# A change to a kernel

A Trainium2 kernel in raw Bass for eight cores. Each change is traced through the code before it is run; then its result is given, and at the end why.

## The inputs

From the reference program:

~~~python
D_MODEL = 2048
BATCH = 32
SEQ = 256
DEPTH = 2
DEC_BATCH = 4
DEC_SEQ = 1024
PAST_LEN = 256
GRID_W = 64
N_BRANCH = 4
BRANCH_W = D_MODEL // 2
QK_NOPE = 128
QK_ROPE = 64
V_HEAD = 128
N_HEADS = BRANCH_W // V_HEAD
Q_LORA = 512
KV_LORA = 256
ROPE_BASE = 10000.0
Q_BLOCK = 128
SHORT_K = 3
POOL_WINDOWS = (2, 4, 8, 16)
POOL_GROUPS = 4
POOL_GW = BRANCH_W // POOL_GROUPS
CONF_K = 31
EPS = 1e-6
SEG_SIZES = (Q_LORA, KV_LORA + QK_ROPE, BRANCH_W,
             BRANCH_W, BRANCH_W, BRANCH_W, BRANCH_W,
             BRANCH_W, BRANCH_W,
             2 * BRANCH_W, BRANCH_W,
             N_BRANCH * D_MODEL)
IN_COLS = Q_LORA + KV_LORA + QK_ROPE + 10 * BRANCH_W + N_BRANCH * D_MODEL
kernel_name = "hybrid_mla_conv_pool_conformer_diffusion_step"
def setup_inputs(seed: int = 0) -> dict:
    key = jax.random.key(seed)
    ks = jax.random.split(key, 26)
    f32 = jnp.float32
    nrm = lambda k, shape, s: jax.random.normal(k, shape, f32) * s
    D, W = D_MODEL, BRANCH_W
    return {
        'x_prompt': nrm(ks[0], (BATCH, SEQ, D), 1.0),
        'x_sample': nrm(ks[1], (DEC_BATCH, DEC_SEQ, D), 1.0),
        'cache_kv': nrm(ks[2], (DEC_BATCH, DEPTH, PAST_LEN, KV_LORA + QK_ROPE), 1.0),
        'c': nrm(ks[3], (DEC_BATCH, D), 1.0),
        'c_ctx': nrm(ks[4], (D,), 1.0),
        'w_ada': nrm(ks[5], (DEPTH, D, 3 * D), 0.5 * D ** -0.5),
        'b_ada': nrm(ks[6], (DEPTH, 3 * D), 0.02),
        'norm_w': 1.0 + nrm(ks[7], (DEPTH, D), 0.05),
        'w_in': nrm(ks[8], (DEPTH, D, IN_COLS), D ** -0.5),
        'q_norm_w': 1.0 + nrm(ks[9], (DEPTH, Q_LORA), 0.05),
        'w_qb': nrm(ks[10], (DEPTH, Q_LORA, N_HEADS * (QK_NOPE + QK_ROPE)), Q_LORA ** -0.5),
        'kv_norm_w': 1.0 + nrm(ks[11], (DEPTH, KV_LORA), 0.05),
        'w_kvb': nrm(ks[12], (DEPTH, KV_LORA, N_HEADS * (QK_NOPE + V_HEAD)), KV_LORA ** -0.5),
        'conv3_w': nrm(ks[13], (DEPTH, SHORT_K, W), SHORT_K ** -0.5),
        'conv3_b': nrm(ks[14], (DEPTH, W), 0.02),
        'pool_w': nrm(ks[15], (DEPTH, POOL_GROUPS, POOL_GW, POOL_GW), POOL_GW ** -0.5),
        'pool_scale': 1.0 + nrm(ks[16], (DEPTH, W), 0.05),
        'dw_w': nrm(ks[17], (DEPTH, CONF_K, W), CONF_K ** -0.5),
        'dw_b': nrm(ks[18], (DEPTH, W), 0.02),
        'cln_w': 1.0 + nrm(ks[19], (DEPTH, W), 0.05),
        'cln_b': nrm(ks[20], (DEPTH, W), 0.02),
        'w_bproj': nrm(ks[21], (DEPTH, N_BRANCH, W, D), W ** -0.5),
        'w_out': nrm(ks[22], (DEPTH, D, D), D ** -0.5),
        'final_norm_w': 1.0 + nrm(ks[23], (D,), 0.05),
    }
~~~

## The kernel

This version passes the check below. Parts that the changes do not touch are left out, as marked.

~~~python
import contextlib
import numpy as np
import concourse.bass as bass
import concourse.mybir as mybir
from concourse.bass_utils import run_bass_kernel_spmd
F32, BF16 = mybir.dt.float32, mybir.dt.bfloat16
AF = mybir.ActivationFunctionType
ALU = mybir.AluOpType
AX = mybir.AxisListType
D = 2048
W = 1024
EPS = 1e-6
# ... lines 13 to 19 left out
NBLK = _b
NCOPY = NBLK + 58
PAD = 16
# ... lines 23 to 29 stand in the diff
TG = (1024, 512)
ORDER = ((0, 0), (0, 1), (1, 0), (1, 1))
SC = 192.0 ** -0.5
KB = 1024
# ... lines 34 to 38 left out
        self.at = {}
        self.plan = plan.get(name, {}) if plan else None
    def up(self, key, by=1):
        assert key not in self.at, (self.name, key)
        self.n += by
        self.at[key] = self.n
        return self.sem, by
# ... lines 46 to 53 left out
    def wait_ge(self, sig, key):
        v = sig.value(key)
        if self.had.get(sig.name, 0) < v:
            self.h.wait_ge(sig.sem, v)
            self.had[sig.name] = v
# ... lines 59 to 62 left out
def build_program(plan=None):
    nc = bass.Bass("TRN2", target_bir_lowering=False)
    di = lambda n, s, dt=F32: nc.dram_tensor(n, s, dt, kind="ExternalInput").ap()
# ... lines 66 to 68 left out
    condT = di("condT", [128, 32])
# ... lines 70 to 73 left out
    w_qb = di("w_qb", [2, 3, 128, 4 * 512])
    w_kvb = di("w_kvb", [2, 2, 128, 2 * 1024])
    pool_w = di("pool_w", [2, 128, 8 * 256])
    w_bproj = di("w_bproj", [2, 16, 2, 128, 16 * 128])
# ... lines 78 to 83 stand in the diff
    rope = di("rope", [2, 128, 1024])
    invcs = [di("invc0", [1, 256]), di("invc1", [1, 128])]
    kmask = di("kmask", [4, 1280], BF16)
    qsel = di("qsel", [4, 8 * 1024], BF16)
    flag = di("flag", [128, 1])
# ... lines 89 to 94 stand in the diff
        ones_t = sb("ones_t", [128, 128])
        identb = sb("identb", [128, 128], BF16)
        id2 = sb("id2", [2, 2])
        pvs = [sb(f"pv{l}", [128, NPV]) for l in range(2)]
        cond_f = sb("cond_f", [128, 32])
        cond_b = sb("cond_b", [128, 32], BF16)
        modT = [sb(f"modT{l}", [128, 96]) for l in range(2)]
# ... lines 102 to 107 stand in the diff
        ssum = sb("ssum", [128, 8])
        icT = sb("icT", [128, 256])
        ASZ = 201 * KB
        arena = sb("arena", [128, ASZ // 4])
        psum = es.enter_context(nc.psum_tensor("psum", [128, 8 * 512], F32))
        ones, ident2 = ones_t[:], id2[:]
        S = lambda n: Signal(nc, es, n, plan)
        pe_tile, act_tile, dve_tile = S("pe_tile"), S("act_tile"), S("dve_tile")
# ... lines 116 to 122 stand in the diff
        d_mask = [S(f"d_mask{i}") for i in range(2)]
        d_cache = [S(f"d_cache{i}") for i in range(3)]
        d_kvo = [S(f"d_kvo{i}") for i in range(3)]
        d_invc = S("d_invc")
        d_res = [S(f"d_res{i}") for i in range(12)]
        d_yo = [S(f"d_yo{i}") for i in range(8)]
        d_fx = [S(f"d_fx{i}") for i in range(8)]
        d_fy = [S(f"d_fy{i}") for i in range(8)]
        d_last = S("d_last")
        pe, act, dve, pool, sp = (Engine(h) for h in (nc.tensor, nc.scalar, nc.vector, nc.gpsimd, nc.sync))
        HT, YA, YB, YC, YD, WR, SCR = (k * KB for k in (0, 32, 48, 64, 80, 96, 140))
        YS = (YA, YB, YC, YD)
        def vw(off, dt, n, p0=0, parts=128):
            if dt == BF16:
                return arena[p0:p0 + parts, off // 4:(off + 2 * n) // 4].bitcast(BF16)
            return arena[p0:p0 + parts, off // 4:off // 4 + n]
        def ch(off, dt, n, c, t0=0, t1=None, p0=0, parts=128):
            t1 = n if t1 is None else t1
# ... lines 141 to 144 left out
        def pcol(l, name, i):
            return pvs[l][:, PV[name] + i:PV[name] + i + 1]
# ... lines 147 to 160 left out
        GS = [G(0), G(1)]
# ... lines 162 to 181 left out
        y_v = lambda g, b, c, *t: ch(YS[b], BF16, TG[g], c, *t)
        hT_v = lambda g, k, *t: ch(HT, BF16, 1024, k, *t) if g == 0 else ch((YA if k < 8 else YD) + 8 * KB, BF16, 512, k % 8, *t)
        def PT_v(g, buf, k0, k1, t0, t1):
            n = GS[g].QB * 128
            if k0 >= 8:
                v = vw(SCR + 52 * KB + 512 + buf * 2 * KB, BF16, 2 * n).rearrange("p (k q) -> p k q", q=n)
                return v[:, k0 - 8:k1 - 8, t0:t1]
            nk = min(8, GS[g].nkt)
# ... lines 190 to 202 stand in the diff
        bgs_v = lambda c, t0, t1: vw(SCR + 32 * KB + (c % 2) * 4 * KB + t0 * 4, F32, t1 - t0)
        gbs_v = lambda c, t0, t1: vw(SCR + 40 * KB + (c % 2) * 4 * KB + t0 * 4, F32, t1 - t0)
        cgs_v = lambda t0, t1: vw(SCR + 48 * KB + t0 * 4, F32, t1 - t0)
# ... lines 206 to 235 left out
        def padv(off, gs, d, th=None):
            v = vw(off, F32, gs.NWP).rearrange("p (s l) -> p s l", s=gs.nseq)
            if th is None:
                return v[:, :, PAD + d:PAD + d + 256]
            return v[:, 2 * th:2 * th + 2, PAD + d:PAD + d + 256]
        def hv(ap):
            return ap.rearrange("p (s l) -> p s l", s=2)
        def sv(ap, gs):
            return ap.rearrange("p (s l) -> p s l", s=gs.nseq)
        def bk(b, n0=0, n1=512, parts=128, nb=1):
            return psum[0:parts, b * 512 + n0:b * 512 + n1]
        def bkb(b, n):
            return psum[:, b * 512:(b + 1) * 512].bitcast(BF16)[:, 0:n]
        bank_of, worder, w_last = {}, [], {}
# ... lines 250 to 271 left out
        def ada_tick(l, g, n):
            return ADA_STEPS[n] if (l, g) == (0, 0) else None
# ... lines 274 to 285 left out
        def pe_program():
# ... lines 287 to 290 left out
            def claim(key, sig, freed):
                b = pos[0]
                pos[0] = (b + 1) % 8
                if ring[b] is not None:
                    pe.wait_ge(ring[b][0], ring[b][1])
                ring[b] = (sig, freed)
                bank_of[key] = b
                return b
# ... lines 299 to 312 left out
            def group(out, pairs, key):
                for i, (a, b) in enumerate(pairs):
                    ins = t.matmul(out, lhsT=a, rhs=b, start=(i == 0), stop=(i == len(pairs) - 1))
                ins.then_inc(*pe_tile.up(key))
            def proj(l, g, name, c, th, eng, freed=None, M=128):
                key = (l, g, name, c, th)
                wkey = ("kpe", l, g) if name == "kpe" else ("win", l, g, WBLK[name] + c)
                n = wt(wkey)
                wv = wslot(n)[:, 0:16 * M].rearrange("p (k m) -> p k m", k=16)
                sig = act_tile if eng == "act" else dve_tile
                b = claim(key, sig, freed or key)
                group(bk(b, parts=M), [(wv[:, k, :], hT_v(g, k, th * 512, th * 512 + 512)) for k in range(16)], key)
                w_last[n] = key
# ... lines 326 to 337 left out
            def ada_turn(la, nb, i):
                key = ("adat", la, nb)
                b = claim(key, dve_tile, key)
                pe.wait_ge(dve_tile, ("ada", la, nb))
                for j in range(4):
                    ins = t.matmul(bk(b, j * 2, j * 2 + 2), lhsT=brow_v(i)[:, j * 128:(j + 1) * 128], rhs=ident2, start=True, stop=True)
                ins.then_inc(*pe_tile.up(key))
# ... lines 345 to 441 left out
            def attention(l, g):
# ... lines 443 to 451 left out
                def scores(i):
# ... lines 453 to 456 left out
                    for k0 in range(0, Lk, 512):
# ... lines 458 to 460 left out
                        ins = t.matmul(o, lhsT=qTp_v(g, h, q0, q0 + 128, 0, kp), rhs=kpT_v(kb0 + k0, kb0 + k0 + m, 0, kp), start=False, stop=True)
                    ins.then_inc(*pe_tile.up(key))
                def turn(i):
                    pe.wait_ge(dve_tile, (l, g, "pn", i))
                    for k8 in range(0, nkt, 8):
# ... lines 466 to 468 left out
                        for j in range(n8):
                            ins = t.transpose(bkb(b, n8 * 128)[:, j * 128:(j + 1) * 128], P_v(i, Lk)[:, (k8 + j) * 128:(k8 + j + 1) * 128], identb[:])
# ... lines 471 to 486 left out
                for i in range(n_it + 4):
# ... lines 488 to 490 left out
                        values(i - 4)
                    if 0 <= i - 2 < n_it:
# ... lines 493 to 522 stand in the diff
                for th in range(gs.NH):
                    pe.wait_ge(dve_tile, (l, g, "ls2", 7, th))
                    key = (l, g, "l1", th)
# ... lines 526 to 542 left out
            def branch_c(l, g):
                gs = GS[g]
                def stage1(name, c):
                    for th in range(gs.NH):
                        proj(l, g, name, c, th, "act")
                def stage3(gi):
# ... lines 549 to 551 left out
                    for dc in range(2):
                        for th in range(gs.NH):
                            sl = (th * 512, th * 512 + 512)
# ... lines 555 to 652 left out
        def act_program():
            a = act.h
            def own():
                act.wait_all(act_tile)
            def evict(out, key, func=AF.Copy, scale=1.0, parts=128, n=512, done=None):
                act.wait_ge(pe_tile, key)
                a.activation(out=out, in_=bk(bank_of[key], 0, n, parts), func=func, scale=scale).then_inc(*act_tile.up(done or key))
# ... lines 660 to 758 left out
            def attention(l, g):
# ... lines 760 to 765 left out
                for i in range(n_it + 3):
# ... lines 767 to 774 left out
                    if 0 <= j < n_it:
# ... lines 776 to 778 left out
                        if prev >= 0:
                            act.wait_ge(pe_tile, (l, g, "po", prev))
                        act.wait_ge(pe_tile, key)
                        n8 = min(8, nkt)
                        qi = it[j][4]
                        a.activation(out=PT_v(g, buf, 0, n8, qi * 128, qi * 128 + 128), in_=bkb(bank_of[key], n8 * 128).rearrange("p (k q) -> p k q", k=n8),
# ... lines 785 to 823 stand in the diff
                    act.wait_ge(pe_tile, (l, g, "l1", th))
                    a.activation(out=mean_v(th), in_=bk(bank_of[(l, g, "l1", th)]), func=AF.Copy, scale=1.0 / W).then_inc(*act_tile.up((l, g, "mean", th)))
                    act.wait_ge(dve_tile, (l, g, "var", th))
                    a.activation(out=rstd_v(th), in_=rstd_v(th), func=AF.Sqrt, bias=epsT[:], scale=1.0).then_inc(*act_tile.up((l, g, "sd", th)))
# ... lines 828 to 866 left out
                def stage1(c):
                    if c >= 3:
                        act.wait_ge(dve_tile, (l, g, "pooled", c - 3))
                    for th in range(gs.NH):
                        evict(hv_pad(bufA_o(c), gs, th), (l, g, "xp", c, th), sp_in=True)
                def stage2(gi):
                    if gi >= 1:
                        act.wait_ge(dve_tile, (l, g, "pw", gi * 2 - 1, gs.NH - 1))
                    for cc in range(2):
                        for th in range(gs.NH):
                            evict(gcs_v(g, cc, th * 512, th * 512 + 512), (l, g, "gc", gi * 2 + cc, th), AF.Silu)
                def hv_pad(off, gs_, th):
                    return padv(off, gs_, 0, th)
                def evict(out, key, func=AF.Copy, sp_in=False):
                    act.wait_ge(pe_tile, key)
                    src = bk(bank_of[key])
                    a.activation(out=out, in_=hv(src) if sp_in else src, func=func).then_inc(*act_tile.up(key))
# ... lines 884 to 947 left out
        def dve_program():
            d = dve.h
            def own():
                dve.wait_all(dve_tile)
            def tt_(out, x, y, op, key):
                d.tensor_tensor(out=out, in0=x, in1=y, op=op).then_inc(*dve_tile.up(key))
            def evict(out, key, scale=None, parts=128, n=512):
                dve.wait_ge(pe_tile, key)
                src = bk(bank_of[key], 0, n, parts)
                if scale is None:
                    d.tensor_copy(out=out, in_=src).then_inc(*dve_tile.up(key))
                else:
                    d.tensor_scalar(out=out, in0=src, scalar1=scale, scalar2=None, op0=ALU.mult).then_inc(*dve_tile.up(key))
            def ada_row(la, nb, i):
                key = ("ada", la, nb)
                dve.wait_ge(pe_tile, key + (3,))
                if 2 <= i < 8:
                    dve.wait_ge(pe_tile, ("adat", 0, ADA_FIRST[i - 2]))
                d.tensor_copy(out=brow_v(i), in_=bk(bank_of[key], parts=2)).then_inc(*dve_tile.up(key))
            def ada_col(la, nb):
                key = ("adat", la, nb)
                dve.wait_ge(pe_tile, key)
                tt_(modT[la][:, nb * 8:nb * 8 + 8], bk(bank_of[key], 0, 8), baT[la][:, nb * 8:nb * 8 + 8], ALU.add, key)
                if 4 <= nb < 8:
                    own()
                    q = nb - 4
                    mv = modT[la][:].rearrange("p (c j) -> p j c", j=2)
                    for cnd in range(2):
                        d.scalar_tensor_tensor(out=amod[la][:, cnd * 16 + 4 * q:cnd * 16 + 4 * q + 4], in0=mv[:, cnd, 16 + 4 * q:20 + 4 * q], scalar=1.0,
                                               in1=pvs[la][:, PV["normw"] + 4 * q:PV["normw"] + 4 * q + 4], op0=ALU.add, op1=ALU.mult).then_inc(
                            *dve_tile.up(("am", la, cnd, q)))
                    dve_tile.at[("mod", la, q)] = dve_tile.n
# ... lines 980 to 1120 left out
            def attention(l, g):
# ... lines 1122 to 1127 left out
                for i in range(n_it + 5):
                    if i < n_it:
                        dve.wait_ge(pe_tile, (l, g, "S", i))
# ... lines 1131 to 1136 left out
                    if 0 <= j < n_it:
                        qbase, kb0, h, b0, qi = it[j]
                        if qi == gs.QB - 1:
                            nq, t0 = gs.QB * 128, qbase + b0 * 128
                            key = (l, g, "po", j)
                            dve.wait_ge(pe_tile, key)
                            yv = y_v(g, 0, h, t0, t0 + nq)
# ... lines 1144 to 1152 left out
                    if 0 <= j < n_it and nkt > 8:
# ... lines 1154 to 1156 left out
                        if prev >= 0:
                            dve.wait_ge(pe_tile, (l, g, "po", prev))
                        dve.wait_ge(pe_tile, key)
                        d.tensor_copy(out=PT_v(g, (j // gs.QB) % 2, 8, nkt, qi * 128, qi * 128 + 128),
                                      in_=bkb(bank_of[key], (nkt - 8) * 128).rearrange("p (k q) -> p k q", k=nkt - 8)).then_inc(*dve_tile.up((l, g, "pc", j, 8)))
                dve_tile.at[(l, g, "attend")] = dve_tile.n
            def halo(off, gs):
                v = vw(off, F32, gs.NWP).rearrange("p (s l) -> p s l", s=gs.nseq)
                ns = gs.nseq
                d.tensor_scalar(out=v[:, 0:ns - 1, PAD + 256:PAD + 256 + PAD], in0=v[:, 1:ns, PAD:PAD + PAD], scalar1=flagT[:], scalar2=None, op0=ALU.mult)
                return d.tensor_scalar(out=v[:, 1:ns, 0:PAD], in0=v[:, 0:ns - 1, 256:256 + PAD], scalar1=flagT[:], scalar2=None, op0=ALU.mult)
            def branch_d(l, g):
# ... lines 1169 to 1229 stand in the diff
                    dve.wait_ge(act_tile, (l, g, "mean", th))
                    dve.wait_ge(pe_tile, (l, g, "l2", th))
                    tt_(rstd, mean, mean, ALU.mult, (l, g, "m2", th))
                    own()
                    d.scalar_tensor_tensor(out=rstd, in0=bk(bank_of[(l, g, "l2", th)]), scalar=1.0 / W, in1=rstd, op0=ALU.mult, op1=ALU.subtract).then_inc(
# ... lines 1235 to 1237 left out
            def ln_apply(l, g, c):
                gs = GS[g]
                for th in range(gs.NH):
# ... lines 1241 to 1254 stand in the diff
                dve.wait_ge(pe_tile, (l, g, "l2", gs.NH - 1))
                d.memset(vw(cxp_o, F32, gs.NWP), 0.0).then_inc(*dve_tile.up((l, g, "cxz")))
                for c in range(8):
                    ad = ada_tick(l, g, 8 + c)
# ... lines 1259 to 1275 left out
                    av = sv(acc, gs)
# ... lines 1277 to 1312 left out
                    dve.wait_ge(act_tile, (l, g, "xp", c, gs.NH - 1))
# ... lines 1314 to 1407 left out
            def final(m):
                k, th = m // 2, m % 2
                dve.wait_ge(d_fx[m % 8], m)
                xv = fx_v(m)
# ... lines 1412 to 1418 stand in the diff
                    k, th = m % 16, m // 16
                    if k == 0:
# ... lines 1421 to 1463 left out
        def sp_program():
# ... lines 1465 to 1478 left out
            def low_rank(l, g):
# ... lines 1480 to 1499 left out
                for c in range(2):
                    for th in range(gs.NH):
                        sp.wait_ge(dve_tile, (l, g, "kn", c, th))
                    s.dma_start(out=kv_os[g][l, c * 128:(c + 1) * 128, :], in_=ckv_v(g, c)).then_inc(*d_kvo[c].up((l, g), 16))
            def invc_load(l, g):
                n = 64 * GS[g].nseq
                if (l, g) != ORDER[0]:
                    sp.wait_ge(dve_tile, ORDER[ORDER.index((l, g)) - 1] + ("ydone",))
                s.dma_start(out=icT[:, 0:n], in_=bass.AP(invcs[g].tensor, 0, [[0, 128], [1, n]])).then_inc(*d_invc.up((l, g), 16))
            def final_load(m):
                k, th = m // 2, m % 2
                if m >= 8:
                    sp.wait_ge(d_fy[m % 8], m - 8)
                sp.wait_ge(d_yo[m % 8], (1, 0, m))
                s.dma_start(out=fx_v(m), in_=part(scr[1][0], k, th)).then_inc(*d_fx[m % 8].up(m, 16))
# ... lines 1515 to 1520 stand in the diff
                N = 16 * gs.NH
                xs = xin[g] if l == 0 else scr[0][g]
                sp.wait_ge(pe_tile, (l, g, "mbp", 15, gs.NH - 1, 2))
                sp.wait_ge(dve_tile, (l, g, "mg", 15, gs.NH - 1))
                def res_load(n):
                    if n >= 12:
                        sp.wait_ge(dve_tile, (l, g, "o", n - 12))
                    if l == 1:
                        sp.wait_ge(d_yo[n % 8], (0, g, n))
                    s.dma_start(out=xres_v(n), in_=part(xs, n // gs.NH, n % gs.NH)).then_inc(*d_res[n % 12].up((l, g, n), 16))
# ... lines 1531 to 1535 left out
                for n in range(N):
                    if n + 8 < N:
                        res_load(n + 8)
                    if (l, g) != (1, 1):
                        sp.wait_ge(dve_tile, (l, g, "o", n))
                        s.dma_start(out=part(scr[l][g], n // gs.NH, n % gs.NH), in_=yo_v(l, g, n)).then_inc(*d_yo[n % 8].up((l, g, n), 16))
                    if NX:
                        for m in norm_pieces(nxt, n):
                            if m + 6 < NX:
                                norm_load(*nxt, m + 6)
# ... lines 1546 to 1552 stand in the diff
            for l, g in ORDER:
                low_rank(l, g)
                invc_load(l, g)
                if (l, g) == (1, 1):
                    for th in range(2):
# ... lines 1558 to 1567 stand in the diff
                        if j >= 4:
                            sp.wait_ge(dve_tile, (0, 1, "nadd", max(1, j - 4)))
                        s.dma_start(out=nsq_v(j), in_=part(xin[1], j, 0)).then_inc(*d_xs[j % 4].up(j, 16))
                if (l, g) == (0, 1):
                    sp.wait_ge(pe_tile, (l, g, "po", len(GS[g].items) - 1))
                    for th in range(2):
                        sp.wait_ge(dve_tile, (0, 0, "rsr", th))
# ... lines 1575 to 1577 left out
            for n in range(16):
                sp.wait_ge(dve_tile, ("fz", n))
                s.dma_start(out=part(youts[1], n, 0), in_=yo_v(1, 1, n)).then_inc(*d_last.up(n, 16))
            sp.wait_ge(d_last, 15)
            for m in range(24, 32):
                sp.wait_ge(d_fy[m % 8], m)
            for l, g in ORDER:
                for c in range(3):
                    sp.wait_ge(d_kvo[c], (l, g))
        pe_program()
        pool_program()
# ... lines 1589 to 1595 stand in the diff
    build_program()
    return build_program(build_program.plan)
def _rope_tables(identity):
# ... lines 1599 to 1634 left out
def _pvec(norm_w, q_norm_w, kv_norm_w, conv3_w, conv3_b, pool_scale, dw_w, dw_b, cln_w, cln_b):
    out = np.zeros((2, 128, NPV), np.float32)
    fm = lambda v: np.ascontiguousarray(v.reshape(-1, 128).T)
    for l in range(2):
        o = out[l]
        o[:, PV["normw"]:PV["normw"] + 16] = fm(norm_w[l])
        o[:, PV["qnw"]:PV["qnw"] + 4] = fm(q_norm_w[l])
        o[:, PV["kvnw"]:PV["kvnw"] + 2] = fm(kv_norm_w[l])
# ... lines 1643 to 1653 stand in the diff
def _rows(w):
    l, r, c = w.shape
    return np.ascontiguousarray(w.reshape(l, r // 128, 128, c).transpose(0, 2, 1, 3)).reshape(l, 128, (r // 128) * c)
# ... lines 1657 to 1666 left out
def kernel(x_prompt, x_sample, cache_kv, c, c_ctx, w_ada, b_ada, norm_w, w_in, q_norm_w, w_qb, kv_norm_w, w_kvb,
           conv3_w, conv3_b, pool_w, pool_scale, dw_w, dw_b, cln_w, cln_b, w_bproj, w_out, final_norm_w):
    A = lambda v: np.ascontiguousarray(np.asarray(v, dtype=np.float32))
# ... lines 1670 to 1673 left out
    eye = np.eye(128, dtype=np.float32)
# ... lines 1675 to 1677 left out
        qsel[r_, :, r_ * 256:(r_ + 1) * 256] = 1.0
    qsel = qsel.reshape(4, 8192).astype(mybir.dt.np(BF16))
# ... lines 1680 to 1685 stand in the diff
    km_s, km_p = _kmask(False), _kmask(True)
    g0_prompts = {i: list(range(8 + 4 * (i - 4), 12 + 4 * (i - 4))) for i in range(4, 8)}
# ... lines 1688 to 1721 left out
~~~

## The check

Each version is built for the chip and then run in the instruction-level simulator with its race detector on. The run must end, and the outputs must be finite and agree with the reference within bounds. A version can fail by a data race, a semaphore race, a deadlock, NaN or inf, wrong values, a read of memory that it has not written, or a refusal by the build. The simulator fills memory that was never written with NaN and refuses most reads of bytes that still belong to an earlier tile. The race detector takes semaphore waits and drains, with what follows from them, as order. Queue order serves between TensorE's matmuls and transposes, except in the row-tile case below; on another engine it does not order a compute instruction's write after an earlier compute instruction's read, whatever the distance. It also counts as data races, when nothing orders them, two engines on one PSUM bank and 32-partition quadrant, reads included; two matmuls from different row tiles of one tiling mode into one bank and quadrant; and two Pool instructions in which different Q7 cores both read or both write the same 16 partitions, the cores being counted from each operand's start partition. A wait on an engine's compute instruction covers its earlier compute instructions. Most reads of SBUF or PSUM bytes last written under another tensor's name are refused, padding included.

## Change 1, to the kernel above

~~~diff
--- before.py
+++ after.py
@@ -23,7 +23,7 @@
 PV = {}
 _o = 0
 for _n, _w in (("normw", 16), ("qnw", 4), ("kvnw", 2), ("c3w", 24), ("c3b", 8), ("pscale", 8),
-               ("dww", 248), ("dwb", 8), ("clnw", 8), ("clnb", 8)):
+               ("dwb", 8), ("clnw", 8), ("clnb", 8)):
     PV[_n] = _o
     _o += _w
 NPV = _o
@@ -78,6 +78,8 @@
     w_out = di("w_out", [2, 16, 128, 16 * 128])
     pvec = di("pvec", [2, 128, NPV])
     fnw = di("fnw", [128, 16])
+    ctap = di("ctap", [2, 8, 128, 320])
+    cmask = di("cmask", [128, 16])
     consts = di("consts", [128, 128])
     eye = di("eye", [128, 128], BF16)
     eye2 = di("eye2", [2, 2])
@@ -89,6 +91,8 @@
     youts = [do("y0", [D, TG[0]]), do("y1", [D, TG[1]])]
     kv_os = [do("kv_o0", [2, 320, TG[0]]), do("kv_o1", [2, 320, TG[1]])]
     scr = [[nc.dram_tensor(f"scr{l}_{g}", [D, TG[g]], F32, kind="Internal").ap() for g in range(2)] for l in range(2)]
+    conv_u = [[nc.dram_tensor(f"conv_u{l}_{g}", [8, 128 * TG[g]], BF16, kind="Internal").ap() for g in range(2)] for l in range(2)]
+    conv_y = [[nc.dram_tensor(f"conv_y{l}_{g}", [8, 128 * TG[g]], F32, kind="Internal").ap() for g in range(2)] for l in range(2)]
     wcopy = [nc.dram_tensor(f"wcopy{l}", [NCOPY, 128, 2048], BF16, kind="Internal").ap() for l in range(2)]
     with contextlib.ExitStack() as es:
         sb = lambda n, s, dt=F32: es.enter_context(nc.sbuf_tensor(n, s, dt))
@@ -102,6 +106,7 @@
         baT = [sb(f"baT{l}", [128, 96]) for l in range(2)]
         amod = [sb(f"amod{l}", [128, 32]) for l in range(2)]
         fnwT = sb("fnwT", [128, 16])
+        maskT = sb("maskT", [128, 16])
         epsT = sb("epsT", [128, 1])
         flagT = sb("flagT", [128, 1])
         smax = sb("smax", [128, 8])
@@ -116,7 +121,10 @@
         NW = 11
         w_in_slot = [S(f"w_slot{i}") for i in range(NW)]
         w_copied = [S(f"w_copied{i}") for i in range(NW)]
-        d_const = [S(f"d_const{i}") for i in range(10)]
+        d_const = [S(f"d_const{i}") for i in range(11)]
+        d_tap, d_uo, d_xt = S("d_tap"), S("d_uo"), S("d_xt")
+        d_co = [S(f"d_co{i}") for i in range(2)]
+        d_vv = [S(f"d_vv{i}") for i in range(2)]
         d_x = [S(f"d_x{i}") for i in range(16)]
         d_xs = [S(f"d_xs{i}") for i in range(4)]
         d_rope = [S(f"d_rope{i}") for i in range(2)]
@@ -190,13 +198,17 @@
             v = vw(YD + buf * nk * n * 2, BF16, nk * n).rearrange("p (k q) -> p k q", q=n)
             return v[:, k0:k1, t0:t1]
         vv_v = lambda g, c, *t: ch(SCR, F32, TG[g], c, *t)
-        up_o = lambda i: YB + i * 4608
-        upb_o = lambda i: YB + 9216 + i * 2304
-        dg_v = lambda i, k: vw(YC + i * 6 * KB + k * 256, BF16, 128)
-        sgb_v = lambda i, t0, t1: vw(SCR + 32 * KB + (i % 2) * 4 * KB + t0 * 4, F32, t1 - t0)
+        bank_v = lambda c, i: vw(YB + (c % 2) * 10 * KB + i * 256, BF16, 128)
+        bank_all = lambda c: vw(YB + (c % 2) * 10 * KB, BF16, 5120).rearrange("p (k m j) -> p k m j", m=16, j=8)
+        u_v = lambda gs: vw(YC + 4 * KB, BF16, gs.T).rearrange("p (e a) -> p e a", e=8)
+        xt_v = lambda gs: vw(YC + 6 * KB, BF16, gs.T).rearrange("p (s a) -> p s a", s=8)
+        xp_v = lambda gs, c: vw(YC + 8 * KB + (c % 2) * 2304, BF16, 8 * gs.nseq * 36).rearrange("p (s q a) -> p s q a", s=8, q=gs.nseq)
+        tap_v = lambda: vw(YC + 12800, F32, 320)
+        yt_v = lambda c, th: vw(SCR + 48 * KB + (c % 2) * 4 * KB + th * 2 * KB, F32, 512)
+        sgb_v = lambda t0, t1: vw(SCR + 32 * KB + t0 * 4, F32, t1 - t0)
         lsum_v = lambda k, th: vw(SCR + 40 * KB + (k * 2 + th) * 2 * KB, F32, 512)
-        lsq_v = lambda n: vw(SCR + 48 * KB + (n % 4) * 2 * KB, F32, 512)
-        brow_v = lambda i: vw(SCR + (i % 2) * 2 * KB if i < 8 else YB + 14 * KB, F32, 512, 0, 2)
+        lsq_v = lambda n: vw(SCR + 36 * KB + (n % 2) * 2 * KB, F32, 512)
+        brow_v = lambda i: vw(SCR + (i % 2) * 2 * KB if i < 8 else YC + 14 * KB if i < 16 else YB + 14 * KB, F32, 512, 0, 2)
         mean_v = lambda th: vw(YC + th * 4 * KB, F32, 512)
         rstd_v = lambda th: vw(YC + th * 4 * KB + 2 * KB, F32, 512)
         lt_v = lambda n: vw(YC + 8 * KB + (n % 2) * 2 * KB, F32, 512)
@@ -493,30 +505,38 @@
                         turn(i - 2)
             def branch_d(l, g):
                 gs = GS[g]
-                def stage1(c):
-                    a = ada_tick(l, g, c)
+                def gate(c):
+                    for th in range(gs.NH):
+                        proj(l, g, "gd", c, th, "act")
+                def conv(c):
+                    pe.wait_ge(dve_tile, (l, g, "xp", c))
+                    pe.wait_ge(dve_tile, (l, g, "bank", c))
+                    A = gs.T // 8
+                    for th in range(gs.NH):
+                        key = (l, g, "cv", c, th)
+                        b = claim(key, act_tile, key)
+                        for j in range(512 // A):
+                            sub = th * (512 // A) + j
+                            out = bk(b, j * A, j * A + A).rearrange("p (q a) -> p q a", q=gs.nseq)
+                            for k in range(5):
+                                ins = t.matmul(out, lhsT=bank_v(c, sub * 5 + k), rhs=xp_v(gs, c)[:, sub, :, k:k + 32], start=(k == 0), stop=(k == 4))
+                        ins.then_inc(*pe_tile.up(key))
+                for k in range(10):
+                    a = ada_tick(l, g, k) if k < 8 else None
                     if a:
                         ada(*a)
-                    for th in range(gs.NH):
-                        proj(l, g, "glub", c, th, "act")
-                    for th in range(gs.NH):
-                        proj(l, g, "glua", c, th, "dve")
-                    for th in range(gs.NH):
-                        proj(l, g, "gd", c, th, "act")
+                    if k < 8:
+                        for name in ("glub", "glua"):
+                            for th in range(gs.NH):
+                                proj(l, g, name, k, th, "act" if name == "glub" else "dve")
+                    if k == 9:
+                        gate(6)
+                    if k >= 2:
+                        conv(k - 2)
+                    if k >= 3:
+                        gate(k - 3 if k < 9 else 7)
                     if a:
-                        ada_turn(*a, 8 + c)
-                def stage2(c):
-                    pe.wait_ge(act_tile, (l, g, "dg", c))
-                    u = vw(upb_o(c % 2), BF16, gs.NWP).rearrange("p (s l) -> p s l", s=gs.nseq)
-                    for th in range(gs.NH):
-                        key = (l, g, "cv", c, th)
-                        b = claim(key, act_tile, (l, g, "lsq", c, th))
-                        group(hv(bk(b)), [(dg_v(c % 2, k), u[:, 2 * th:2 * th + 2, PAD + k - 15:PAD + k - 15 + 256]) for k in range(24)], key)
-                stage1(0)
-                for c in range(8):
-                    if c + 1 < 8:
-                        stage1(c + 1)
-                    stage2(c)
+                        ada_turn(*a, 8 + k)
                 b_units(l, g, 0, ("bg",))
                 b_units(l, g, 1, ("bg",))
                 b_units(l, g, 0, ("gb", "cg"))
@@ -785,39 +805,41 @@
                                      func=AF.Copy).then_inc(*act_tile.up((l, g, "pc", j, 0)))
             def branch_d(l, g):
                 gs = GS[g]
-                def stage1(c):
+                def gate(c):
+                    for th in range(gs.NH):
+                        evict(y_v(g, 3, c, th * 512, th * 512 + 512), (l, g, "gd", c, th), AF.Silu)
+                def conv(c):
                     if c >= 2:
-                        act.wait_ge(dve_tile, (l, g, "glua", c - 2, gs.NH - 1))
-                    for th in range(gs.NH):
-                        evict(sgb_v(c, th * 512, th * 512 + 512), (l, g, "glub", c, th), AF.Sigmoid)
-                    for th in range(gs.NH):
-                        evict(y_v(g, 3, c, th * 512, th * 512 + 512), (l, g, "gd", c, th), AF.Silu)
-                    act.wait_ge(dve_tile, (l, g, "halo", c))
-                    if c >= 2:
-                        act.wait_ge(pe_tile, (l, g, "cv", c - 2, gs.NH - 1))
-                    a.activation(out=vw(upb_o(c % 2), BF16, gs.NWP), in_=vw(up_o(c % 2), F32, gs.NWP), func=AF.Copy).then_inc(*act_tile.up((l, g, "upb", c)))
-                    for k in range(24):
-                        ins = a.activation(out=dg_v(c % 2, k), in_=identb[:], func=AF.Copy, scale=pcol(l, "dww", c * 31 + k))
-                    ins.then_inc(*act_tile.up((l, g, "dg", c)))
-                def stage2(c):
-                    for th in range(gs.NH):
-                        key = (l, g, "cv", c, th)
-                        act.wait_ge(dve_tile, (l, g, "tap", c, th, 30))
-                        a.activation(out=vv_v(g, c, th * 512, th * 512 + 512), in_=bk(bank_of[key]), func=AF.Identity, bias=pcol(l, "dwb", c)).then_inc(
-                            *act_tile.up(key))
+                        act.wait_ge(d_co[c % 2], (l, g, c - 2))
+                    for th in range(gs.NH):
+                        evict(yt_v(c, th), (l, g, "cv", c, th))
+                def squares(c):
+                    act.wait_ge(d_vv[c % 2], (l, g, c))
+                    for th in range(gs.NH):
                         n = c * gs.NH + th
-                        if n >= 4:
-                            act.wait_ge(dve_tile, (l, g, "lsn", n - 4))
-                        a.activation(out=lsq_v(n), in_=bk(bank_of[key]), func=AF.Square, bias=pcol(l, "dwb", c)).then_inc(*act_tile.up((l, g, "lsq", c, th)))
+                        if c >= 1 and (c - 1) * gs.NH + th >= gs.NH + 1 or gs.NH == 1 and c >= 3:
+                            act.wait_ge(dve_tile, (l, g, "lsn", n - 2))
+                        a.activation(out=lsq_v(n) if c > 0 else lsum_v(1, th), in_=vv_v(g, c, th * 512, th * 512 + 512), func=AF.Square,
+                                     bias=pcol(l, "dwb", c)).then_inc(*act_tile.up((l, g, "lsq", c, th)))
                 act.wait_ge(dve_tile, (l, g, "attend"))
                 act.wait_ge(pe_tile, (l, g, "po", len(gs.items) - 1))
                 own()
-                stage1(0)
-                for c in range(8):
-                    if c + 1 < 8:
-                        stage1(c + 1)
-                    stage2(c)
+                for k in range(10):
+                    if k < 8:
+                        if k >= 1:
+                            act.wait_ge(dve_tile, (l, g, "glua", k - 1, gs.NH - 1))
+                        for th in range(gs.NH):
+                            evict(sgb_v(th * 512, th * 512 + 512), (l, g, "glub", k, th), AF.Sigmoid)
+                    if k == 9:
+                        gate(6)
+                    if k >= 2:
+                        conv(k - 2)
+                    if k >= 3:
+                        gate(k - 3 if k < 9 else 7)
+                        squares(k - 3)
+                squares(7)
                 own()
+                act.wait_ge(dve_tile, (l, g, "ls2", 7, gs.NH - 1))
                 b_gate(l, g, 0)
                 b_gate(l, g, 1)
                 for th in range(gs.NH):
@@ -1169,61 +1191,69 @@
                 gs = GS[g]
                 dve.wait_ge(pe_tile, (l, g, "po", len(gs.items) - 1))
                 for i in range(2):
-                    d.memset(vw(up_o(i), F32, gs.NWP), 0.0).then_inc(*dve_tile.up((l, g, "uz", i)))
-                def stage1(c):
-                    ad = ada_tick(l, g, c)
-                    if ad:
-                        ada_row(*ad, 8 + c)
-                    if (l, g) == (1, 1):
-                        for m in range(4 * c, 4 * c + 4):
-                            final(m)
-                    own()
-                    if c >= 2:
-                        dve.wait_ge(act_tile, (l, g, "upb", c - 2))
+                    d.memset(vw(YC + 8 * KB + i * 2304, BF16, 8 * gs.nseq * 36), 0.0).then_inc(*dve_tile.up((l, g, "xz", i)))
+                def product(c):
+                    if c >= 1:
+                        dve.wait_ge(d_uo, (l, g, c - 1))
+                    A = 64
                     for th in range(gs.NH):
                         key = (l, g, "glua", c, th)
                         dve.wait_ge(pe_tile, key)
                         dve.wait_ge(act_tile, (l, g, "glub", c, th))
-                        tt_(padv(up_o(c % 2), gs, 0, th), hv(bk(bank_of[key])), hv(sgb_v(c, th * 512, th * 512 + 512)), ALU.mult, key)
+                        out = u_v(gs)[:, :, th * A:(th + 1) * A].rearrange("p e a -> p a e")
+                        tt_(out, bk(bank_of[key]).rearrange("p (a e) -> p a e", e=8), sgb_v(th * 512, th * 512 + 512).rearrange("p (a e) -> p a e", e=8), ALU.mult, key)
+                def padded(c):
+                    if c >= 2:
+                        dve.wait_ge(pe_tile, (l, g, "cv", c - 2, gs.NH - 1))
+                    dve.wait_ge(d_xt, (l, g, c))
+                    v = xp_v(gs, c)
+                    own()
+                    d.tensor_copy(out=v[:, :, :, 2:34], in_=xt_v(gs).rearrange("p s (q a) -> p s q a", q=gs.nseq)).then_inc(*dve_tile.up((l, g, "xc_", c)))
                     if gs.GEN:
                         own()
-                        halo(up_o(c % 2), gs).then_inc(*dve_tile.up((l, g, "halo", c)))
+                        for q in range(3):
+                            d.tensor_scalar(out=v[:, :, q, 34:36], in0=v[:, :, q + 1, 2:4], scalar1=flagT[:], scalar2=None, op0=ALU.mult)
+                            ins = d.tensor_scalar(out=v[:, :, q + 1, 0:2], in0=v[:, :, q, 32:34], scalar1=flagT[:], scalar2=None, op0=ALU.mult)
+                        ins.then_inc(*dve_tile.up((l, g, "xp", c)))
                     else:
-                        dve_tile.at[(l, g, "halo", c)] = dve_tile.n
-                    if ad:
-                        ada_col(*ad)
-                def stage2(c):
-                    own()
-                    for th in range(gs.NH):
-                        key = (l, g, "cv", c, th)
-                        dve.wait_ge(pe_tile, key)
-                        av = hv(bk(bank_of[key]))
-                        for k in range(24, 31):
-                            d.scalar_tensor_tensor(out=av, in0=padv(up_o(c % 2), gs, k - 15, th), scalar=pcol(l, "dww", c * 31 + k), in1=av,
-                                                   op0=ALU.mult, op1=ALU.add).then_inc(*dve_tile.up((l, g, "tap", c, th, k)))
-                            own()
+                        dve_tile.at[(l, g, "xp", c)] = dve_tile.n
+                def matrices(c):
+                    if c >= 2:
+                        dve.wait_ge(pe_tile, (l, g, "cv", c - 2, gs.NH - 1))
+                    dve.wait_ge(d_tap, (l, g, c))
+                    d.tensor_tensor(out=bank_all(c), in0=tap_v().rearrange("p (k j) -> p k j", j=8).unsqueeze(2).to_broadcast([128, 40, 16, 8]),
+                                    in1=maskT[:].unsqueeze(1).unsqueeze(3).to_broadcast([128, 40, 16, 8]), op=ALU.mult).then_inc(*dve_tile.up((l, g, "bank", c)))
                 def sums(c):
                     for th in range(gs.NH):
                         sl = (th * 512, th * 512 + 512)
                         dve.wait_ge(act_tile, (l, g, "lsq", c, th))
                         s1, s2, n = lsum_v(0, th), lsum_v(1, th), c * gs.NH + th
-                        if c == 1:
+                        if c == 0:
+                            d.tensor_scalar(out=s1, in0=vv_v(g, 0, *sl), scalar1=pcol(l, "dwb", 0), scalar2=None, op0=ALU.add).then_inc(*dve_tile.up((l, g, "ls1", c, th)))
+                            dve_tile.at[(l, g, "ls2", c, th)] = dve_tile.n
+                        else:
                             own()
-                            tt_(s1, vv_v(g, 0, *sl), vv_v(g, 1, *sl), ALU.add, (l, g, "ls1", c, th))
-                            tt_(s2, lsq_v(th), lsq_v(n), ALU.add, (l, g, "ls2", c, th))
-                            dve_tile.at[(l, g, "lsn", th)] = dve_tile.n
-                        elif c > 1:
-                            own()
-                            tt_(s1, s1, vv_v(g, c, *sl), ALU.add, (l, g, "ls1", c, th))
+                            d.scalar_tensor_tensor(out=s1, in0=vv_v(g, c, *sl), scalar=pcol(l, "dwb", c), in1=s1, op0=ALU.add, op1=ALU.add).then_inc(
+                                *dve_tile.up((l, g, "ls1", c, th)))
                             tt_(s2, s2, lsq_v(n), ALU.add, (l, g, "ls2", c, th))
                         dve_tile.at[(l, g, "lsn", n)] = dve_tile.n
-                stage1(0)
-                for c in range(8):
-                    if c + 1 < 8:
-                        stage1(c + 1)
-                    stage2(c)
-                    if c >= 1:
-                        sums(c - 1)
+                for k in range(10):
+                    ad = ada_tick(l, g, k) if k < 8 else None
+                    if ad:
+                        ada_row(*ad, 8 + k)
+                    if (l, g) == (1, 1) and k < 8:
+                        for m in range(4 * k, 4 * k + 4):
+                            final(m)
+                    if k < 8:
+                        product(k)
+                    if 1 <= k < 9:
+                        matrices(k - 1)
+                        padded(k - 1)
+                    if ad:
+                        ada_col(*ad)
+                    if k >= 4:
+                        sums(k - 4)
+                sums(6)
                 sums(7)
                 for th in range(gs.NH):
                     mean, rstd = mean_v(th), rstd_v(th)
@@ -1241,14 +1271,17 @@
                     n = c * gs.NH + th
                     sl = (th * 512, th * 512 + 512)
                     own()
-                    tt_(lt_v(n), vv_v(g, c, *sl), mean_v(th), ALU.subtract, (l, g, "lc", c, th))
+                    d.scalar_tensor_tensor(out=lt_v(n), in0=vv_v(g, c, *sl), scalar=pcol(l, "dwb", c), in1=mean_v(th), op0=ALU.add, op1=ALU.subtract).then_inc(
+                        *dve_tile.up((l, g, "lc", c, th)))
                     own()
                     tt_(lt_v(n), lt_v(n), rstd_v(th), ALU.mult, (l, g, "lx", c, th))
                 for th in range(gs.NH):
                     n = c * gs.NH + th
                     sl = (th * 512, th * 512 + 512)
                     dve.wait_ge(act_tile, (l, g, "ls", c, th))
-                    tt_(y_v(g, 3, c, *sl), lt_v(n), y_v(g, 3, c, *sl), ALU.mult, (l, g, "yd", c, th))
+                    E = 8 // gs.NH
+                    yv = y_v(g, 3, c).rearrange("p (a e) -> p e a", e=8)[:, th * E:th * E + E, :]
+                    tt_(yv, lt_v(n).rearrange("p (e a) -> p e a", e=E), yv, ALU.mult, (l, g, "yd", c, th))
             def branch_b(l, g):
                 gs = GS[g]
                 own()
@@ -1412,7 +1445,7 @@
                 d.scalar_tensor_tensor(out=xv, in0=xv, scalar=fnwT[:, k:k + 1], in1=rs_v(th * 512, th * 512 + 512), op0=ALU.mult, op1=ALU.mult).then_inc(
                     *dve_tile.up(("fy", m)))
             d.memset(epsT[:], EPS).then_inc(*dve_tile.up("eps"))
-            for k in range(10):
+            for k in range(11):
                 dve.wait_ge(d_const[k], "c")
             def first_adds(m0, m1):
                 for m in range(m0, m1):
@@ -1515,6 +1548,39 @@
             def final_store(m):
                 sp.wait_ge(dve_tile, ("fy", m))
                 s.dma_start(out=part(youts[0], m // 2, m % 2), in_=fx_v(m)).then_inc(*d_fy[m % 8].up(m, 16))
+            def branch_d(l, g):
+                gs = GS[g]
+                A, R_ = gs.T // 8, 128 * gs.T
+                sp.wait_ge(pe_tile, (l, g, "po", len(gs.items) - 1))
+                def taps(c):
+                    if c >= 1:
+                        sp.wait_ge(dve_tile, (l, g, "bank", c - 1))
+                    s.dma_start(out=tap_v(), in_=ctap[l, c]).then_inc(*d_tap.up((l, g, c), 16))
+                taps(0)
+                for k in range(10):
+                    if k < 8:
+                        for th in range(gs.NH):
+                            sp.wait_ge(dve_tile, (l, g, "glua", k, th))
+                        s.dma_start(out=conv_u[l][g][k].rearrange("(p n) -> p n", p=128), in_=vw(YC + 4 * KB, BF16, gs.T)).then_inc(*d_uo.up((l, g, k), 16))
+                        if k >= 1:
+                            taps(k)
+                        sp.wait_ge(d_uo, (l, g, k))
+                        if k >= 1:
+                            sp.wait_ge(dve_tile, (l, g, "xc_", k - 1))
+                        s.dma_start(out=xt_v(gs), in_=conv_u[l][g][k].rearrange("(s p a) -> p s a", s=8, a=A)).then_inc(*d_xt.up((l, g, k), 16))
+                    if k >= 2:
+                        c = k - 2
+                        for th in range(gs.NH):
+                            sp.wait_ge(act_tile, (l, g, "cv", c, th))
+                        s.dma_start(out=conv_y[l][g][c].rearrange("(s p a) -> p s a", s=8, a=A),
+                                    in_=vw(SCR + 48 * KB + (c % 2) * 4 * KB, F32, gs.T).rearrange("p (s a) -> p s a", s=8)).then_inc(*d_co[c % 2].up((l, g, c), 16))
+                        sp.wait_ge(d_co[c % 2], (l, g, c))
+                        s.dma_start(out=vv_v(g, c), in_=conv_y[l][g][c].rearrange("(p n) -> p n", p=128)).then_inc(*d_vv[c % 2].up((l, g, c), 16))
+                    if (l, g) == (1, 1) and k < 8:
+                        for m in range(4 * k, 4 * k + 4):
+                            final_store(m)
+                            if m + 8 < 32:
+                                final_load(m + 8)
             def output(l, g):
                 gs = GS[g]
                 nxt = NEXT[(l, g)]
@@ -1546,7 +1612,7 @@
                 for k in range(8):
                     d_yo[k].at[(l, g, "last")] = d_yo[k].n
             for k, (out, src) in enumerate(((ones_t[:], consts), (identb[:], eye), (id2[:], eye2), (baT[0][:], b_ada[0]), (baT[1][:], b_ada[1]),
-                                            (fnwT[:], fnw), (cond_f[:], condT), (pvs[0][:], pvec[0]), (pvs[1][:], pvec[1]), (flagT[:], flag))):
+                                            (fnwT[:], fnw), (cond_f[:], condT), (pvs[0][:], pvec[0]), (pvs[1][:], pvec[1]), (flagT[:], flag), (maskT[:], cmask))):
                 s.dma_start(out=out, in_=src).then_inc(*d_const[k].up("c", 16))
             for k in range(16):
                 s.dma_start(out=ch(YA, F32, 1024, k), in_=xin[0][k * 128:(k + 1) * 128, :]).then_inc(*d_x[k].up((0, 0, k), 16))
@@ -1558,10 +1624,7 @@
                         sp.wait_ge(dve_tile, (1, 0, "rsr", th))
                     for m in range(8):
                         final_load(m)
-                    for m in range(32):
-                        final_store(m)
-                        if m + 8 < 32:
-                            final_load(m + 8)
+                branch_d(l, g)
                 if (l, g) == (0, 0):
                     sp.wait_ge(dve_tile, (0, 0, "ydone"))
                     for j in range(16):
@@ -1589,7 +1652,7 @@
         act_program()
         dve_program()
         sp_program()
-        sigs = [pe_tile, act_tile, dve_tile, d_invc, d_last] + w_in_slot + w_copied + d_const + d_x + d_xs + d_rope + d_mask + d_cache + d_kvo + d_res + d_yo + d_fx + d_fy
+        sigs = [pe_tile, act_tile, dve_tile, d_invc, d_last, d_tap, d_uo, d_xt] + d_co + d_vv + w_in_slot + w_copied + d_const + d_x + d_xs + d_rope + d_mask + d_cache + d_kvo + d_res + d_yo + d_fx + d_fy
         build_program.plan = {q.name: q.at for q in sigs}
     return nc
 def program():
@@ -1643,11 +1706,19 @@
         o[:, PV["c3w"]:PV["c3w"] + 24] = conv3_w[l].reshape(3, 8, 128).transpose(2, 1, 0).reshape(128, 24)
         o[:, PV["c3b"]:PV["c3b"] + 8] = fm(conv3_b[l])
         o[:, PV["pscale"]:PV["pscale"] + 8] = fm(pool_scale[l])
-        o[:, PV["dww"]:PV["dww"] + 248] = dw_w[l].reshape(31, 8, 128).transpose(2, 1, 0).reshape(128, 248)
         o[:, PV["dwb"]:PV["dwb"] + 8] = fm(dw_b[l])
         o[:, PV["clnw"]:PV["clnw"] + 8] = fm(cln_w[l])
         o[:, PV["clnb"]:PV["clnb"] + 8] = fm(cln_b[l])
     return out
+def _taps(dw_w):
+    out = np.zeros((2, 64, 16, 8, 5, 8), np.float32)
+    for i in range(8):
+        for k in range(5):
+            for j in range(8):
+                tap = 8 * (k - 2) + i - j + 15
+                if 0 <= tap < 31:
+                    out[:, :, :, i, k, j] = dw_w[:, tap].reshape(2, 64, 16)
+    return np.ascontiguousarray(out.reshape(2, 8, 8, 128, 40).transpose(0, 1, 3, 2, 4)).reshape(2, 8, 128, 320)
 def _cols(w, n):
     l, r, c = w.shape
     return np.ascontiguousarray(w.reshape(l, r // 128, 128, c // n, n).transpose(0, 3, 2, 1, 4)).reshape(l, c // n, 128, (r // 128) * n)
@@ -1680,6 +1751,7 @@
     shared = dict(**_weights(*map(A, (w_ada, w_in, w_qb, w_kvb, pool_w, w_bproj, w_out))), b_ada=np.ascontiguousarray(bad),
                   pvec=_pvec(*map(A, (norm_w, q_norm_w, kv_norm_w, conv3_w, conv3_b, pool_scale, dw_w, dw_b, cln_w, cln_b))),
                   fnw=np.ascontiguousarray(A(final_norm_w).reshape(16, 128).T), consts=np.ones((128, 128), np.float32),
+                  ctap=_taps(A(dw_w)), cmask=np.ascontiguousarray(np.repeat(eye[0:16, 0:16], 8, axis=0)),
                   eye=eye.astype(mybir.dt.np(BF16)), eye2=np.ascontiguousarray(eye[0:2, 0:2]), invc1=_invc(256, 512), qsel=qsel)
     rope_s, rope_i = _rope_tables(False), _rope_tables(True)
     invc_s, invc_p = _invc(1024, 1024), _invc(256, 1024)
~~~

### Trace

1. The hunks in order.
 - `PV`/`NPV`: the 248 `dww` columns go.
 - Inputs `ctap`, `cmask`; DRAM scratch `conv_u`, `conv_y`; SBUF `maskT` [128,16].
 - Semaphores: `d_const` grows to 11; `d_tap`, `d_uo`, `d_xt`, `d_co[2]`, `d_vv[2]` are added.
 - Views: banks in YB to YC+4K, `u_v`, `xt_v`, `xp_v`, `tap_v` in YC, `yt_v` at SCR+48K, one `sgb_v`, two `lsq_v` slots, `brow_v` moved for i in 8..15.
 - PE `branch_d`: ten-trip pipeline, 40 conv matmuls per channel block.
 - ACT: `gate`, `conv`, `squares`.
 - DVE: `product`, `padded`, `matrices`, `sums`.
 - `ln_apply`: bias added late, output permuted.
 - SP: `branch_d` with round trips through DRAM; final stores move in.
 - Host: `_taps`, `cmask`.

2. Space. Bank 1 ends at YB+20K = YC+4K. `u_v` is 2 KiB to YC+6K, `xt_v` to YC+8K. `xp_v` takes 2 × 2304 bytes (8·4·36·2) to YC+12800. `tap_v` takes 1280 to 14080, under `brow_v` at 14336, which ends at 16384. In SCR: vv 0 to 32K, sgb to 36K, lsq to 40K, lsum to 48K, yt to 56K. None of these overlap one another within the branch. Outside the arena, `pvs` shrinks by 1984 bytes and `maskT` adds 64.

3. Is the shuffle right? `product` puts token 8a+e at column e·A+a. The `(p n)` store makes the flat index (channel·8+e)·A+a; the `(s p a)` load makes it (s·128+p')·A+a. So p' = (channel mod 16)·8+e and s = channel//16. `cmask` row p' is one at m = p'//8, which agrees. Tap `8 * (k - 2) + i - j + 15` matches `xp_v(...)[..., k:k + 32]` with data starting at 2. For g=0, A=128 gives four subs per bank; for g=1, A=64 gives eight. The reshape in `_taps` yields s·40+k·8+j, the order that `bank_all` and `bank_v(c, sub*5+k)` use. It closes.

4. Is the way back right? `conv_y` gives channel p, column e·A+a. Statistics are per column, so the permutation is harmless. In `ln_apply`, E=4 for g=0, so th covers e = 4th..4th+3, 512 columns, and the gate is read with the same permutation. The `dwb` bias appears in `sums`, in `squares` and in "lc". Values are consistent. The consumer waits on "yd" are left out.

5. Legality. `matrices` has three free dims [40,16,8], two SBUF inputs starting at partition 0, and an SBUF bf16 output. Matmul outputs stay in one bank. Each sub finishes its five matmuls before the next `start`, so clearing the bank's written bits, which the Trainium skill's PSUM page describes, loses no open sum. No refusal is visible.

6. DMA semaphores. `d_uo` k is waited by SP before k+1 is issued. `d_xt` k+1 follows `xc_` k, issued after DVE's `d_xt` wait. `d_tap` c follows "bank" c-1. `d_vv[c%2]` for c+2 follows ACT's cv c+2, which ACT issues after `squares(c)` waited on c. Each slot has one DMA in flight.

7. Could the engines wait in a circle? At k=5, ACT needs glua 4, then cv 3. PE's conv 3 needs xp 3, produced by DVE at k=4. DVE at k=4 needs d_xt 3, from SP trip 3. `squares(2)` needs d_vv 2 from SP trip 4, which needs cv 2 from ACT trip 4. `sums(1)` at k=5 needs lsq from ACT k=4. PE and ACT both put gate 6 before conv 7 and gate 7 after. Every edge goes back; no cycle.

8. Small reuses. `u_v` is guarded by `d_uo` c-1, xt by `xc_`, xp and the banks by cv c-2, sgb by glua k-1, yt by `d_co` c-2. In the halo code, the columns written (0:2, 34:36) and read (2:4, 32:34) are disjoint, and `own()` stands after the copy. These close.

9. Is lsq, now two slots, guarded? ACT writes `lsq_v(n) if c > 0 else lsum_v(1, th)`, slot n % 2, after `if c >= 1 and (c - 1) * gs.NH + th >= gs.NH + 1 or gs.NH == 1 and c >= 3`. For g=0, NH=2:
 - c=1: n=2 in slot 0, n=3 in slot 1. First uses, no wait needed.
 - c=2, th=0: n=4 in slot 0. The test is 2 >= 3, false, and NH is not 1. No wait.
 - c=2, th=1: n=5 in slot 1. 3 >= 3, waits on lsn 3.
 - c=3, th=0: 4 >= 3, waits on lsn 4.
 - c=7, th=1: waits on lsn 13.
So n=4 overwrites n=2 without a wait on lsn 2. For NH=1, n=2 is the first use of slot 0, and c=3 waits on lsn 1, so g=1 is sound.

10. Does something else order n=4 after the read of n=2? That read is `tt_(s2, s2, lsq_v(n), ALU.add, ...)` in `sums(1)`, called by `if k >= 4: sums(k - 4)` at DVE trip 5, last in the trip after `product(5)`, `matrices(4)` and `padded(4)`. ACT writes n=4 in `squares(2)`, at its trip 5. Its waits until then are glua 4 (DVE trip 4), pe glub 5, d_co for block 1, pe cv 3 (behind xp 3 and bank 3, DVE trip 4), pe gd 2, and d_vv 2 (SP trip 4). None reaches the end of DVE trip 5.

11. Could a bank claim carry that order? Without ada each trip makes eight claims (glub, glua, cv, gd, two each), so each claim waits for its own kind one trip earlier: glua 4, cv 2, gd 1. With an ada tick in (0,0), added DVE frees before gd 2 are "adat" from trip 4 or the "ada" row of trip 5; `ada_row` precedes `product(5)`, and `ada_col` precedes `sums`. Visible weight releases hang on PE. In (1,0), `ADA_STEPS` is not used at all. No path is found.

12. So ACT's write of 2 KiB at SCR+36K and DVE's read of the same bytes are unordered in groups (0,0) and (1,0). The overview page of the Trainium skill says that engines are ordered only by semaphores. The lsn 3 wait for n=5 comes after the write in question.

13. Remaining places. `b_gate` waits for ls2 7 before reusing sgb and lsq. `cgs_v` over yt is covered by d_vv 6 and 7, issued after `d_co`. Means over bank 1 follow PE's l1. Final loads stay eight ahead. No second fault is visible.

14. Weighing: layout, space, legality and progress hold. The guard of lsq is one short for NH=2, and its absence does not depend on timing, since the detector goes by order. Values may well come out right when DVE is ahead, yet the pair remains unordered. The forecast is a data race on lsq slot 0 between ACT's square for block 2, th 0 and DVE's sum for block 1, th 0.

Verdict before the run: it fails with a data race (chance of passing: 6 in 100).

### Result

The version failed with a data race.

~~~text
RaceCondition: Single-core race (core 0)
WRITE(arena) without proper synchronization with prior op WRITE(arena) which is Activation instruction #275, but this WRITE is only synchronized with Activation instructions through #274.
Prior Instruction I-31258 : ACT Activation out=[dt.float32@arena_set+45056:[[51456, 128], [1, 512]]] in=[dt.float32@arena_set+36864:[[51456, 128], [1, 512]], dt.float32@pv0_set+63:[[86, 128], [1, 1]], 1, 0] func=ActivationFunctionType.Square  update:S[act_tile]++1
Current Instruction I-31275 : ACT Activation out=[dt.float32@arena_set+45056:[[51456, 128], [1, 512]]] in=[dt.float32@arena_set+37888:[[51456, 128], [1, 512]], dt.float32@pv0_set+64:[[86, 128], [1, 1]], 1, 0] func=ActivationFunctionType.Square  update:S[act_tile]++1
~~~

## Trying a fix

Step 9 found it. Element 45056 is `lsq_v` slot 0 at SCR+36K; biases 63 and 64 mark the Square writes for n=2 and n=4. The skipped wait on lsn 2 would order both this write pair and DVE's read. The guard needs `n >= gs.NH + 2`.

~~~diff
--- before.py
+++ after.py
@@ -818,5 +818,5 @@
                     for th in range(gs.NH):
                         n = c * gs.NH + th
-                        if c >= 1 and (c - 1) * gs.NH + th >= gs.NH + 1 or gs.NH == 1 and c >= 3:
+                        if n >= gs.NH + 2:
                             act.wait_ge(dve_tile, (l, g, "lsn", n - 2))
                         a.activation(out=lsq_v(n) if c > 0 else lsum_v(1, th), in_=vv_v(g, c, th * 512, th * 512 + 512), func=AF.Square,
~~~

Block 0 goes to `lsum_v`, so lsq starts at n=NH and each slot is reused from n=NH+2. The added wait on lsn 2 falls in the trip where n=5 already waits on lsn 3, a later DVE instruction, so it adds no circle. NH=1 is unchanged. The remaining risk is a hidden fault, chiefly in the left-out consumers of the permuted "yd" output, whose waits may no longer cover their columns. Chance of passing: 77 in 100.

The patched version passed the check.

The pass confirms that one missing wait was the whole fault for the check, and that the left-out consumers of the permuted "yd" output, which the forecast doubted, hold there. The patched version was not run on a chip. The patch cures the fault for the check; both lsq slots and the new convolution stay, and only n=4 for NH=2 gains a wait. It gives up ACT's freedom to write n=4 before DVE has read n=2. No other place needs mending for the check.

## Why change 1 failed

By the check's text, queue order on ACT does not put a write after an earlier read, and the message shows that it does not put one after an earlier write either; a semaphore wait or an explicit drain must. So each reuse of an lsq slot has to wait for DVE's read of what the slot held, and DVE had itself waited for that write. The replaced kernel had four slots and `if n >= 4` waiting on lsn n-4, which covered every reuse.

On a chip. This kernel was not run on a chip.

The trace in hindsight. The forecast was right, and so was the cause. Step 9 decided it: "The test is 2 >= 3, false" at n=4, with every other reuse guarded; steps 10 and 11 found no other path. The message names the ACT write of n=2 as the earlier party, where step 14 named DVE's read of it; the same missing lsn 2 wait leaves both pairs open, and the DVE pair is not named by any run. Step 11 rested on `ADA_STEPS` and the weight releases, which are left out; the failure in (0,0) settles that doubt for that group. Whether (1,0) fails too was not shown, since the run stopped in (0,0). The pass of the patched version leaves no second fault for the check.

To carry over, for the check. When a change cuts the slots of a rotating buffer, list for each group size the first iteration that reuses a slot and test the new guard there: with two slots and the first NH entries kept elsewhere, reuse begins at n = NH + 2.
